# A change to a kernel

A Trainium2 kernel in raw Bass. Each change is traced through the code before it is run; then its result is given, and at the end why.

## The inputs

From the reference program:

~~~python
D_MODEL = 1024
BATCH = 1
SEQ = 1024
DEPTH = 1
DEC_BATCH = 8
DEC_SEQ = 16
PAST_LEN = 256
CHUNK = 64
HGRN_BLOCK = CHUNK // 4
A_HEADS = 4
A_DK = 128
A_DV = 128
A_WIDTH = A_HEADS * A_DV
B_WIDTH = D_MODEL // 2
CONV_W = 3
D_FF = 2816
N_IN = 4 * A_WIDTH + 3 * B_WIDTH
EPS = 1e-6
kernel_name = 'hybrid_hgrn2_shortconv_convffn_stream_step'
_drawn_inputs = setup_inputs
def setup_inputs(seed: int = 0) -> dict:
    key = jax.random.key(seed)
    ks = jax.random.split(key, 32)
    D = D_MODEL
    def nrm(k, shape, scale):
        return jax.random.normal(k, shape, jnp.float32) * scale
    return {
        'x_prompt': nrm(ks[0], (BATCH, SEQ, D), 1.0),
        'x_sample': nrm(ks[1], (DEC_BATCH, DEC_SEQ, D), 1.0),
        'state_hgrn': nrm(ks[2], (DEPTH, DEC_BATCH, A_HEADS, A_DK, A_DV), 0.5),
        'state_conv': nrm(ks[3], (DEPTH, DEC_BATCH, CONV_W - 1, B_WIDTH), 1.0),
        'state_ffn_conv': nrm(ks[4], (DEPTH, DEC_BATCH, CONV_W - 1, D_FF), 1.0),
        'c_prompt': nrm(ks[5], (BATCH, D), 1.0),
        'c_sample': nrm(ks[6], (DEC_BATCH, D), 1.0),
        'w_ada': nrm(ks[7], (DEPTH, D, 6 * D), 0.5 * D ** -0.5),
        'b_ada': nrm(ks[8], (DEPTH, 6 * D), 0.02),
        'g_pre_mix': 1.0 + nrm(ks[9], (DEPTH, D), 0.05),
        'g_post_mix': 1.0 + nrm(ks[10], (DEPTH, D), 0.05),
        'g_pre_ffn': 1.0 + nrm(ks[11], (DEPTH, D), 0.05),
        'g_post_ffn': 1.0 + nrm(ks[12], (DEPTH, D), 0.05),
        'w_in': nrm(ks[13], (DEPTH, D, N_IN), D ** -0.5),
        'hgrn_lb_logits': nrm(ks[14], (DEPTH, A_WIDTH), 1.0),
        'hgrn_norm': 1.0 + nrm(ks[15], (DEPTH, A_DV), 0.05),
        'w_pa': nrm(ks[16], (DEPTH, A_WIDTH, D), A_WIDTH ** -0.5),
        'conv_w': nrm(ks[17], (DEPTH, CONV_W, B_WIDTH), CONV_W ** -0.5),
        'w_pb': nrm(ks[18], (DEPTH, B_WIDTH, D), B_WIDTH ** -0.5),
        'w_bgate': nrm(ks[19], (DEPTH, D, 2 * D), D ** -0.5),
        'w_o': nrm(ks[20], (DEPTH, D, D), D ** -0.5),
        'w_up': nrm(ks[21], (DEPTH, D, 2 * D_FF), D ** -0.5),
        'ffn_conv_w': nrm(ks[22], (DEPTH, CONV_W, D_FF), CONV_W ** -0.5),
        'w_down': nrm(ks[23], (DEPTH, D_FF, D), D_FF ** -0.5),
    }
def setup_inputs(seed=0):
    import zlib
    import numpy as np
    out = dict(_drawn_inputs(seed))
    spreads = {}
    factors = {'state_hgrn': 8.0, 'g_post_mix': 3.64, 'g_post_ffn': 4.1, 'hgrn_norm': 5.395}
    for name, (base, spread) in spreads.items():
        noise = np.random.default_rng([zlib.crc32(name.encode()), seed]).standard_normal(out[name].shape)
        drawn = base * np.exp(spread * noise) if base else spread * noise
        out[name] = __import__('jax').numpy.asarray(drawn.astype(out[name].dtype))
    for name, factor in factors.items():
        out[name] = (out[name] * factor).astype(out[name].dtype)
    return out
~~~

## The kernel

This version passes the check below. Parts that the changes do not touch are left out, as marked.

~~~python
from contextlib import ExitStack
import concourse.bass as bass
from concourse import mybir
P = 128
F32 = mybir.dt.float32
F32R = mybir.dt.float32r
U32 = mybir.dt.uint32
ALU = mybir.AluOpType
ACT = mybir.ActivationFunctionType
NEG_HUGE = -3.0e38
LN_FLOOR = 2.0 ** -63
EPS = 1e-6
class Link:
    def __init__(self, eng, sem, base=0):
        self.eng, self.sem, self.base, self.n = eng, sem, base, 0
    def __call__(self, ins):
        self.n += 1
        ins.then_inc(self.sem, 1)
        self.eng.wait_ge(self.sem, self.base + self.n)
def build_trunk(nc, io):
    NP_, D = io["x_prompt"].shape[1:]
    NB, LS = io["x_sample"].shape[:2]
# ... lines 23 to 26 left out
    T = NP_ + NB * LS
    KD = D // P
    KF = DFF // P
    KB = BW // P
    NT = T // P
    NPT = NP_ // P
    NG, G = 3, T // 3
    C = NB + 1
    HALF = D // 2
# ... lines 36 to 45 left out
    def sem(name):
        if name.startswith(("ws_", "late_")):
            if name not in kept:
                kept[name] = nc.alloc_semaphore(name)
            return kept[name]
        if name not in sems:
            sems[name] = nc.alloc_semaphore(f"{name}_part{parts[0]}")
        return sems[name]
# ... lines 54 to 61 left out
    def sb(ctx, name, shape, dt=F32, side="left"):
        return ctx.enter_context(nc.sbuf_tensor(name, shape, dt, side=side))
    def pb(ctx, name, shape):
        return ctx.enter_context(nc.psum_tensor(name, shape, F32))
# ... lines 66 to 68 left out
    SLOTS = 2
# ... lines 70 to 85 left out
        def load(self, sp, u, s, src, raw=None):
# ... lines 87 to 110 left out
        def product(self, pe, u, s, k, moving, bank, between=None):
# ... lines 112 to 130 left out
    with top:
# ... lines 132 to 148 left out
        M = sb(top, "middle", [P, KD, T])
# ... lines 150 to 175 left out
        def conv3_steps(dve, link, U, Us, y, w):
            ys = y[:, NP_:].rearrange("p (b t) -> p b t", t=LS)
            def step(out, u, n, d):
                tap = u[..., d:d + n]
                if d == 0:
                    link(dve.tensor_scalar(out, tap, w[0], None, ALU.mult))
                else:
                    link(dve.scalar_tensor_tensor(out, tap, w[d], out, ALU.mult, ALU.add))
            return [lambda out=out, u=u, n=n, d=d: step(out, u, n, d)
                    for out, u, n in ((y[:, 0:NP_], U[:, :], NP_), (ys, Us[:, :, :], LS)) for d in range(3)]
        def conv3(dve, link, U, Us, y, w):
            for step in conv3_steps(dve, link, U, Us, y, w):
                step()
# ... lines 189 to 221 left out
        with ctx:
# ... lines 223 to 230 left out
            stat = sb(ctx, "stat", [P, NT, 4])
# ... lines 232 to 398 left out
            def qfi_vector(dve):
# ... lines 400 to 462 left out
                for hd in range(H):
                    i, s = hd // 2, hd % 2
                    z, step = groups(ps[s]), [by_group(f[:, :]) for f in ft]
# ... lines 466 to 488 left out
            def qfi_tensor(pe):
# ... lines 490 to 530 left out
                def first_products():
                    def part(s, g, j):
                        a, b = PASSES[j]
                        for kt in range(KD):
                            if s == 0 and j == 0:
                                pe.wait_ge(sem("h_hi"), g * KD + kt + 1)
                            last = pe.matmul(ps[s][:, g, 0:G], ws.halves[:, s, a, kt * P:(kt + 1) * P],
                                             h[:, b, kt, piece(g)], start=(j == 0 and kt == 0),
                                             stop=(j == 1 and kt == KD - 1))
                        return last
# ... lines 541 to 583 left out
        S = sb(rec, "state", [P, HW])
# ... lines 585 to 634 left out
        def chunk_dve(dve, x, u, s, tok, levels, state_update, at_level):
# ... lines 636 to 658 left out
            for l in range(levels):
# ... lines 660 to 662 left out
                half = lambda ap: ap.rearrange("p (n t) -> p n t", t=hh)
# ... lines 664 to 739 left out
        nothing = lambda l: None
# ... lines 741 to 843 left out
        def g_tensor(pe):
# ... lines 845 to 875 left out
            for n in range(H):
                def between(run):
                    step = steps.get(n * 9 + run)
# ... lines 879 to 884 left out
        U = sb(rec, "conv_in", [P, 2 + NP_])
        Us = sb(rec, "conv_in_samples", [P, NB, 2 + LS])
# ... lines 887 to 1047 left out
        def ring_vector(dve):
# ... lines 1049 to 1090 left out
            def state(c):
                dve.wait_ge(sem("p_st"), c + 1)
                dve.wait_ge(sem("p_o"), c + 1)
                for hd in range(H):
                    dve.scalar_tensor_tensor(head(S, hd), head(S, hd), RL[:, c % 2, 0, (hd + 1) * P - 1:(hd + 1) * P],
                                             head(px, hd), ALU.mult, ALU.add).then_inc(sem("p_state"), 1)
# ... lines 1097 to 1279 left out
        gated = sb(mix_bufs, "gated", [P, T])
# ... lines 1281 to 1312 left out
        def mix_scalar(act):
            act.wait_ge(sem("p_state"), H * CHUNKS)
            for k in range(H):
                for g in range(NG):
                    act.wait_ge(sem(f"ring{g}"), H + 3 * k + 3)
                act.activation(branch[:, 0, k, :], TM[:, k, :], ACT.Copy).then_inc(sem("branch_hi"), 1)
            act.activation(SG, SG, ACT.Silu).then_inc(sem("silu_g"), 1)
            for n, (_, _, u0) in enumerate(HALVES):
                if n == 1:
                    ws.arrived(act, u0 - 1, 1)
                    act.wait_ge(sem("readout_gated"), H)
                    for k in range(H):
                        act.activation(branch[:, 0, k, :], Q[:, k, :], ACT.Copy).then_inc(sem("branch_hi"), 1)
# ... lines 1326 to 1329 left out
        def mix_vector(dve):
# ... lines 1331 to 1336 left out
            for n, (_, _, u0) in enumerate(HALVES):
# ... lines 1338 to 1347 left out
                def second_half(j):
# ... lines 1349 to 1351 left out
                    for g in range(NG):
                        part = slice(g * G, (g + 1) * G)
# ... lines 1354 to 1424 left out
        y_rows, y_sample_rows = token_rows("y_prompt", "y_sample")
# ... lines 1426 to 1430 left out
        HK = KD // 2
        TB = sb(late, "h_combined", [P, 2, 3, HK, G], F32R, "right")
        wsum = sb(late, "wup_combined", [P, 4, 2, HK * P], F32R, "right")
        wup_raw = sb(late, "wup_raw", [P, 2, KD * P], side="right")
        U = sb(late, "gate_in", [P, 2 + NP_], side="right")
# ... lines 1436 to 1443 left out
        with ctx:
# ... lines 1445 to 1455 left out
            WHOLE = 6
# ... lines 1457 to 1469 left out
            gate = [room[:, n * D:(n + 1) * D] for n in range(2)]
            gated = [room[:, (2 + n) * D:(3 + n) * D] for n in range(2)]
            small = room[:, 4 * D:]
            Us = small[:, 0:NB * (2 + LS)].rearrange("p (b t) -> p b t", t=2 + LS)
            fw, stat = small[:, 160:163], small[:, 192:192 + NT * 5].rearrange("p (t n) -> p t n", n=5)
# ... lines 1475 to 1487 left out
            A11, A12, A21, A22 = range(4)
            S1, S2, S3, S4 = range(4)
            B_full = {(i, j): M[:, i * HK:(i + 1) * HK, j * G:(j + 1) * G] for i in range(2) for j in range(2)}
# ... lines 1491 to 1493 left out
            T_halves = [TB[:, :, 0], TB[:, :, 1], TB[:, :, 2], block_of_h(0, 1)]
            T_full = [B_full[0, 0], B_full[1, 1], B_full[0, 1], B_full[1, 0]]
# ... lines 1496 to 1504 left out
            Xo = [wide[:, (4 + n) * D:(5 + n) * D] for n in range(5)]
            hidden_slots = [TB[:, :, n // HK, n % HK] for n in range(3 * HK)]
# ... lines 1507 to 1510 left out
            def out_slot(t):
                return (po2[:, 0:2], po2[:, 2:5:2], po2[:, 6:8], po2[:, 3:6:2])[t % 4]
            def history_psum(n):
                return out_slot(3)[0:HISTORY[n][0].shape[1], n // 4, (n % 4) * P:(n % 4 + 1) * P]
            with nc.Block() as block:
                @block.sync
                def _(sp):
# ... lines 1518 to 1549 left out
                    sp.wait_ge(sem("m_mm"), NT + 1)
# ... lines 1551 to 1566 left out
                    def down_weights(q):
                        if q >= 4:
                            sp.wait_ge(sem("wd_lo"), q - 3)
                        f = q % KF
                        sp.dma_start(wd_raw[q % 4], w_dn[f * P:(f + 1) * P, :]).then_inc(sem(f"wd_in{q % 4}"), 16)
                    def hidden_in(q):
# ... lines 1573 to 1575 left out
                        else:
                            sp.wait_ge(sem("down_mm"), q - len(hidden_slots) + 1)
                        sp.wait_ge(sem("ff_out"), 32 * (f + 1))
                        sp.dma_start(f32(hidden_slots[n]), hidden_scratch[:, :, f, r * G:(r + 1) * G].rearrange("n p t -> p n t")) \
                            .then_inc(sem(f"hidden_in{n}"), 16)
                    def x1_in(t):
                        if t >= len(Xo):
                            sp.wait_ge(sem(f"y_out{t - len(Xo)}"), 16)
                        sp.dma_start(Xo[t % len(Xo)], x1_scratch[t * P:(t + 1) * P, :]).then_inc(sem(f"x1_in{t}"), 16)
                    def y_out(t):
                        sp.wait_ge(sem("y"), t + 1)
                        sp.dma_start(y_rows(t) if t < NPT else y_sample_rows, Xo[t % len(Xo)]).then_inc(sem(f"y_out{t}"), 16)
# ... lines 1588 to 1598 left out
                    for q in range(12, STEPS_DOWN):
                        if q == 14:
                            load_gate(sp, gate[0], 1, False, "gate_in")
                            load_gate(sp, gate[1], 1, True, "gate_in")
                            sp.wait_ge(sem("x1_out0"), 16 * (NPT // 2 + 1) + 1)
                            sp.wait_ge(sem("x1_out1"), 16 * (NPT // 2) + 1)
                            for t in range(len(Xo)):
                                x1_in(t)
                            for n, (src, dst) in enumerate(HISTORY):
# ... lines 1608 to 1610 left out
                        hidden_in(q)
                        if q in (KF + 15, 2 * KF + 15):
                            for t in range(3):
                                y_out(q // KF * 3 - 3 + t)
                        if q == KF + 18:
                            for t in range(5, 8):
# ... lines 1617 to 1627 stand in the diff
                        pool.wait_ge(sem("z_hi"), t + 1)
                        z = z_slot(s)
                        pool.tensor_tensor(z[:, 1], M[:, :, bass.ds(t * P, P)], f32(z[:, 0]), ALU.subtract) \
                            .then_inc(sem("z_lo"), 1)
                    def first_weights(n):
# ... lines 1633 to 1638 left out
                        pool.tensor_tensor(lo, source, f32(hi), ALU.subtract).then_inc(sem("first_lo"), 1)
                    def halves_of_tile(t):
                        tok = bass.ds(t * P, P)
                        pool.wait_ge(sem("mid_h"), t + 1)
# ... lines 1643 to 1645 left out
                        pool.tensor_tensor(h[:, 1, :, tok], M[:, :, tok], f32(h[:, 0, :, tok]), ALU.subtract) \
                            .then_inc(sem("mid_lo"), 1)
# ... lines 1648 to 1660 left out
                    def block_lo(n):
                        pool.wait_ge(sem("t_hi"), n + 1)
                        pool.tensor_tensor(T_halves[n][:, 1], T_full[n], f32(T_halves[n][:, 0]), ALU.subtract) \
                            .then_inc(sem("t_lo"), 1)
                    def tile_lo(f, a):
                        pool.wait_ge(sem(f"a{11 + a // 2 * 10 + a % 2}_hi"), f)
                        pool.tensor_tensor(wa[:, a, 1, :], wup_raw[:, a // 2, a % 2 * HK * P:(a % 2 + 1) * HK * P],
                                           f32(wa[:, a, 0, :]), ALU.subtract).then_inc(sem(f"a{11 + a // 2 * 10 + a % 2}_lo"), 1)
                    def sum_lo(f, n):
                        pool.wait_ge(sem(f"s{n + 1}_hi"), f)
                        pool.tensor_tensor(as_blocks(wsum[:, n, 1, :]), S_full[n], f32(as_blocks(wsum[:, n, 0, :])), ALU.subtract) \
                            .then_inc(sem(f"s{n + 1}_lo"), 1)
                    def p5_and_p7(f):
                        pool.wait_ge(sem("p5_snap"), f)
                        pool.wait_ge(sem("p7_snap"), f)
# ... lines 1676 to 1688 stand in the diff
                    for f in range(1, KF):
                        if f > 1:
                            tile_lo(f, A22)
                        if f + 1 < KF:
                            sum_lo(f + 1, S1)
                            sum_lo(f + 1, S2)
                            sum_lo(f + 1, S4)
                            tile_lo(f + 1, A11)
                            tile_lo(f + 1, A12)
                        p5_and_p7(f)
                        if f + 1 < KF:
                            sum_lo(f + 1, S3)
                            tile_lo(f + 1, A21)
                    for q in range(STEPS_DOWN):
                        slot = wd_slot(q)
                        pool.wait_ge(sem("wd_hi"), q + 1)
                        pool.tensor_tensor(slot[:, 1], wd_raw[q % 4].rearrange("p (a n) -> p a n", a=2), f32(slot[:, 0]),
                                           ALU.subtract).then_inc(sem("wd_lo"), 1)
                @block.scalar
                def _(act):
                    def z_hi(t, s):
                        act.activation(z_slot(s)[:, 0], M[:, :, bass.ds(t * P, P)], ACT.Copy).then_inc(sem("z_hi"), 1)
                    z_hi(0, 0)
                    for k in range(KD):
                        act.wait_ge(sem(f"late_wo_in{k}" if k < H else f"wo_in{k}"), 16)
# ... lines 1714 to 1720 stand in the diff
                            link(act.activation(mid_stat[:, at + 1:at + 2], mid_stat[:, at:at + 1], ACT.Ln, scale=1.0 / D,
                                                bias=eps[:, :]))
                            act.activation(mid_stat[:, at + 2:at + 3], mid_stat[:, at + 1:at + 2], ACT.Exp, scale=-0.5) \
                                .then_inc(sem("mid_rstd"), 1)
                        act.wait_ge(sem("mid_xT"), t + 1)
                        act.wait_ge(sem("m_mm"), t + 2)
                        link(act.activation(xn[s].rearrange("p (a n) -> p a n", a=2), m_slot(s), ACT.Square,
                                            accum_out=mid_stat[:, 0:1]))
# ... lines 1729 to 1734 stand in the diff
                        act.wait_ge(sem("mid_rstd"), t * 2 + 2)
                        act.activation(xn[s], X[:, s, :], ACT.Copy, scale=mid_stat[:, 6:7]).then_inc(sem("mid_xn"), 1)
                    with act.Fori(0, NPT // 2 - 1, 1) as i:
                        for s in range(2):
# ... lines 1739 to 1756 stand in the diff
                        if a < 2:
                            act.wait_ge(sem("d_gate"), f)
                        else:
                            act.wait_ge(sem("d_val"), f)
                            if a == A22 and f >= 2:
                                act.wait_ge(sem("p4"), f - 1)
                        act.activation(wa[:, a, 0, :], wup_raw[:, n, a % 2 * HK * P:(a % 2 + 1) * HK * P], ACT.Copy) \
                            .then_inc(sem(name + "_hi"), 1)
                    def sum_hi(f, n):
                        act.wait_ge(sem("s_made"), 4 * (f - 1) + (1, 3, 2, 4)[n])
                        if f >= 2:
                            act.wait_ge(sem(("p5", "p6", "p7", "p3")[n]), f - 1)
                        act.activation(as_blocks(wsum[:, n, 0, :]), S_full[n], ACT.Copy).then_inc(sem(f"s{n + 1}_hi"), 1)
                    def keep(name, f, bank):
                        act.activation(snap[name], pu[:, bank, 0:G], ACT.Copy).then_inc(sem(name + "_snap"), 1)
                    def third_gate(f):
                        act.wait_ge(sem("d_gate"), f + 1)
                        act.wait_ge(sem("conv_read"), f + 1)
                        act.activation(U[:, 2 + 2 * G:], pu[:, GATE2, 0:REST], ACT.Copy).then_inc(sem("gate_rows"), 1)
                        act.activation(Us[:, :, 2:], pu[:, GATE2, REST:G].rearrange("p (b t) -> p b t", t=LS), ACT.Copy) \
                            .then_inc(sem("gate_rows"), 1)
                    def silu(f):
                        act.wait_ge(sem("conv_read"), f + 2)
                        act.activation(y, y, ACT.Silu).then_inc(sem("gate_silu"), 1)
                    def ff_hi(f):
                        act.wait_ge(sem("ff_full"), 2 * f + 2)
                        if f == 0:
                            act.wait_ge(sem("x1_out0"), 16 * (NPT // 2 + 1) + 1)
                            act.wait_ge(sem("x1_out1"), 16 * (NPT // 2) + 1)
# ... lines 1786 to 1803 stand in the diff
                        ahead = f + 1 < KF
                        if f > 1:
                            tile_hi(f, A22)
                        act.wait_ge(sem("p1"), f)
# ... lines 1808 to 1818 stand in the diff
                        if f > 1:
                            act.wait_ge(sem("c21"), f - 1)
                        keep("u2", f, u2_bank(f))
                        if ahead:
                            sum_hi(f + 1, S2)
                        ff_hi(f - 1)
                        if ahead:
                            sum_hi(f + 1, S4)
                            tile_hi(f + 1, A11)
                        third_gate(f)
                        if ahead:
                            tile_hi(f + 1, A12)
                        act.wait_ge(sem("p7"), f)
                        keep("p7", f, C21)
                        if ahead:
                            sum_hi(f + 1, S3)
                            tile_hi(f + 1, A21)
                    def down_hi(q):
# ... lines 1837 to 1839 left out
                        elif q < len(WD_PLACES):
                            act.wait_ge(sem("p4"), KF - 1)
                        else:
                            act.wait_ge(sem("down_mm"), q - len(WD_PLACES) + 1)
                        act.activation(wd_slot(q)[:, 0], wd_raw[q % 4].rearrange("p (a n) -> p a n", a=2), ACT.Copy) \
# ... lines 1845 to 1853 stand in the diff
                            if half == 0:
                                act.sem_inc(sem("out_squared"), 1)
                                link(act.activation(stat[:, t, 2:3], stat[:, t, 0:1], ACT.Identity, scale=1.0 / D,
                                                    bias=eps[:, :]))
                        link(act.activation(stat[:, t, 3:4], stat[:, t, 1:2], ACT.Ln, scale=1.0 / D, bias=stat[:, t, 2:3]))
                        act.activation(stat[:, t, 4:5], stat[:, t, 3:4], ACT.Exp, scale=-0.5).then_inc(sem("out_rstd"), 1)
                    for q in range(3):
                        down_hi(q)
                    silu(KF - 1)
# ... lines 1863 to 1865 left out
                    for q in range(4, STEPS_DOWN):
                        down_hi(q)
                        if q == 6:
# ... lines 1869 to 1875 stand in the diff
                        out_rstd(t)
                @block.vector
                def _(dve):
                    for k in range(KD):
                        dve.wait_ge(sem("wo_hi"), k + 1)
                        dve.tensor_tensor(wo[:, 1, k, :], raw[k], f32(wo[:, 0, k, :]), ALU.subtract) \
                            .then_inc(sem("wo_lo"), 1)
                    def residual(u, s, sample):
# ... lines 1884 to 1893 left out
                        dve.tensor_tensor(flat(X[:, s, :]), flat(X[:, s, :]), m_slot(s), ALU.add).then_inc(sem("x1"), 1)
                    def modulate_tile(u, s):
# ... lines 1896 to 1901 left out
                        dve.tensor_tensor(out, out, sh, ALU.add).then_inc(sem("mid_h"), 1)
                    residual(0, 0, False)
                    residual(0, 1, False)
                    with dve.Fori(0, NPT // 2 - 1, 1) as i:
# ... lines 1906 to 1911 stand in the diff
                        dve.wait_ge(sem("mid_h"), t + 1)
                        dve.wait_ge(sem("mid_hi"), t + 1)
                        dve.tensor_tensor(h[:, 1, :, tok], last_full(t), f32(h[:, 0, :, tok]), ALU.subtract) \
                            .then_inc(sem("mid_lo"), 1)
                    def last_modulate(t, split):
# ... lines 1917 to 1925 left out
                        dve.wait_ge(sem("mid_lo"), SLOTS + split)
                        dve.tensor_tensor(view(out), view(src), sc, ALU.mult).then_inc(sem("mid_pT"), 1)
                        dve.wait_ge(sem("mid_pT"), t + 3)
                        dve.tensor_tensor(view(out), view(out), sh, ALU.add).then_inc(sem("mid_h"), 1)
                    last_modulate(NPT - 2, NPT - 2)
                    last_modulate(NPT - 1, NPT - 2)
# ... lines 1932 to 1948 stand in the diff
                        dve.wait_ge(sem("raw_in0"), 16 * f)
# ... lines 1950 to 1953 left out
                        free(S1)
                        dve.tensor_tensor(S_full[S1], blocks[A21], blocks[A22], ALU.add).then_inc(sem("s_made"), 1)
                        dve.wait_ge(sem("s_made"), 4 * f - 3)
                        free(S2)
                        dve.tensor_tensor(S_full[S2], S_full[S1], blocks[A11], ALU.subtract).then_inc(sem("s_made"), 1)
                        free(S3)
                        dve.tensor_tensor(S_full[S3], blocks[A11], blocks[A21], ALU.subtract).then_inc(sem("s_made"), 1)
                        dve.wait_ge(sem("s_made"), 4 * f - 2)
                        free(S4)
                        dve.tensor_tensor(S_full[S4], blocks[A12], S_full[S2], ALU.subtract).then_inc(sem("s_made"), 1)
                    def conv(f):
                        one = slice(f, f + 1)
                        link = Link(dve, sem("mlp_step"), f * STEPS)
                        dve.tensor_scalar(Us[:, :, 0:2].unsqueeze(3), fst[:, :, :, one], 1.0, None, ALU.mult) \
                            .then_inc(sem("history"), 1)
                        link(dve.tensor_scalar(fw[:, :].unsqueeze(2), fcw[:, :, one], 1.0, None, ALU.mult))
# ... lines 1970 to 1972 left out
                        else:
                            dve.wait_ge(sem("c11"), f)
# ... lines 1975 to 1981 stand in the diff
                            .then_inc(sem("conv_read"), 1)
# ... lines 1983 to 1992 left out
                    def ff_lo(f):
# ... lines 1994 to 1996 left out
                        dve.tensor_tensor(ff[:, 1, :], y, f32(ff[:, 0, :]), ALU.subtract).then_inc(sem("ff_lo"), 1)
                    def gate_first(f):
# ... lines 1999 to 2001 left out
                        dve.tensor_tensor(U[:, 2:2 + G], pu[:, C11, 0:G], snap["p1"], ALU.add).then_inc(sem("c11"), 1)
                    def gate_second(f):
                        dve.wait_ge(sem("p3"), f)
                        dve.wait_ge(sem("u2_snap"), f)
                        dve.tensor_tensor(U[:, 2 + G:2 + 2 * G], pu[:, C12, 0:G], snap["u2"], ALU.add).then_inc(sem("c12"), 1)
                    def value_second(f):
                        dve.wait_ge(sem("p57"), f)
                        dve.tensor_tensor(val[:, G:], pu[:, u2_bank(f), 0:G], snap["p5"], ALU.add).then_inc(sem("c22"), 1)
                    def value_first(f):
                        dve.wait_ge(sem("p4"), f)
                        dve.tensor_tensor(val[:, 0:G], pu[:, C21, 0:G], snap["u2"], ALU.add).then_inc(sem("c21"), 1)
                    dve.memset(U[:, 0:2], 0.0).then_inc(sem("u_zero"), 1)
# ... lines 2014 to 2016 left out
                    for f in range(1, KF):
# ... lines 2018 to 2022 left out
                            combine_weights(f + 1)
# ... lines 2024 to 2039 stand in the diff
                        dve.tensor_tensor(part(gated[t % 2], 0), out_slot(t)[:, 0, :], part(gate[t // NPT], 0), ALU.mult) \
                            .then_inc(sem("out_gated"), 1)
                        dve.wait_ge(sem("out_gated"), 2 * t + 2)
                        dve.wait_ge(sem("out_rstd"), t + 1)
                        dve.wait_ge(sem(f"x1_in{t}"), 16)
                        dve.scalar_tensor_tensor(Xo[t % len(Xo)], gated[t % 2], stat[:, t, 4:5], Xo[t % len(Xo)], ALU.mult,
                                                 ALU.add).then_inc(sem("y"), 1)
                @block.tensor
                def _(pe):
                    def out_product(t, s):
# ... lines 2050 to 2052 left out
                        for half in range(2):
# ... lines 2054 to 2058 left out
                        last.then_inc(sem("m_mm"), 1)
# ... lines 2060 to 2079 left out
                    last.then_inc(sem("m_mm"), 1)
# ... lines 2081 to 2088 left out
                    def first_up(s, g):
                        pe.wait_ge(sem("first_lo"), s + 1)
                        pe.wait_ge(sem("mid_lo"), SLOTS + 3 * (g + 1))
# ... lines 2092 to 2101 left out
                    pe.wait_ge(sem("x1"), NT)
                    first_up(1, 0)
                    pe.wait_ge(sem("mid_pT"), NPT + SLOTS)
                    first_up(1, 1).then_inc(sem("direct_g1"), 1)
                    first_up(0, 2).then_inc(sem("d_gate"), 1)
# ... lines 2107 to 2116 left out
                    for f in range(1, KF):
                        u2 = u2_bank(f)
                        weights_ready("a11", f)
                        if f == 1:
                            pe.wait_ge(sem("mid_pT"), NT + SLOTS)
                        if f >= 3:
                            pe.wait_ge(sem("c22"), f - 2)
                        block_product(wa[:, A11], block_of_h(0, 0), u2).then_inc(sem("p1"), 1)
# ... lines 2125 to 2129 left out
                        block_product(wa[:, A12], block_of_h(1, 0), C11).then_inc(sem("p2"), 1)
# ... lines 2131 to 2135 left out
                        block_product(wsum[:, S1], T_halves[0], C12).then_inc(sem("p5"), 1)
# ... lines 2137 to 2140 left out
                        block_product(wsum[:, S2], T_halves[1], u2, False).then_inc(sem("p6"), 1)
                        weights_ready("s4", f)
                        pe.wait_ge(sem("p5_snap"), f)
                        block_product(wsum[:, S4], block_of_h(1, 1), C12, False).then_inc(sem("p3"), 1)
                        pe.wait_ge(sem("gate_rows"), 2 * f)
                        block_product(wa[:, A11], block_of_h(0, 2), GATE2)
                        block_product(wa[:, A12], block_of_h(1, 2), GATE2, False).then_inc(sem("d_gate"), 1)
# ... lines 2148 to 2153 left out
                        block_product(wsum[:, S3], T_halves[2], C21).then_inc(sem("p7"), 1)
# ... lines 2155 to 2158 left out
                        block_product(wa[:, A22], block_of_h(1, 2), VAL2, False).then_inc(sem("d_val"), 1)
                        if f == 1:
# ... lines 2161 to 2171 stand in the diff
                                pe.wait_ge(sem("c12"), KF - 1)
                            elif t == 1:
                                pe.wait_ge(sem("gate_rows"), 2 * KF)
                            elif t == 2:
                                pe.wait_ge(sem("c22"), KF - 1)
                            elif t == 3:
# ... lines 2178 to 2190 stand in the diff
                            last = down(q, tile)
                        if q % KF < KF - 1:
                            last.then_inc(sem("down_mm"), 1)
                        else:
                            pe.wait_ge(sem("tile_mm"), q // KF * 3 + 3)
                            pe.sem_inc(sem("down_mm"), 1)
                        if q == 3:
                            pe.wait_ge(sem("conv_read"), KF + 1)
                            pe.wait_ge(sem("c21"), KF - 1)
                            pe.wait_ge(sem("ff_full"), 2 * KF)
# ... lines 2201 to 2209 stand in the diff
          "w_pa", "conv_w", "w_pb", "w_bgate", "w_o", "w_up", "ffn_conv_w", "w_down"]
def output_shapes(shape):
# ... lines 2212 to 2235 left out
~~~

## The check

Each version is built for the chip and then run in the instruction-level simulator with its race detector on. The run must end, and the outputs must be finite and agree with the reference within bounds. A version can fail by a data race, a semaphore race, a deadlock, NaN or inf, wrong values, a read of memory that it has not written, or a refusal by the build. The simulator fills memory that was never written with NaN and refuses most reads of bytes that still belong to an earlier tile.

## Change 1, to the kernel above

~~~diff
--- before.py
+++ after.py
@@ -1617,11 +1617,16 @@
                                 x1_in(t)
                         if q == 2 * KF + 18:
                             x1_in(8)
-                    for t in range(6, NT):
+                    for t in range(6, NPT):
                         y_out(t)
+                    for half in range(2):
+                        part = slice(half * HALF, (half + 1) * HALF)
+                        sp.wait_ge(sem("y"), NT + half)
+                        sp.dma_start(y_sample_rows[:, part], Xo[NPT % len(Xo)][:, part]).then_inc(sem(f"y_out{NPT}"), 16)
                     sp.wait_ge(sem("history_out"), 16 * len(HISTORY))
-                    for t in range(NT):
+                    for t in range(NPT):
                         sp.wait_ge(sem(f"y_out{t}"), 16)
+                    sp.wait_ge(sem(f"y_out{NPT}"), 32)
                 @block.gpsimd
                 def _(pool):
                     def z_lo(t, s):
@@ -1676,13 +1681,11 @@
                         pool.tensor_tensor(snap["p5"], snap["p5"], snap["p7"], ALU.add).then_inc(sem("p57"), 1)
                     block_lo(0)
                     block_lo(1)
+                    block_lo(2)
+                    for n in (S1, S2, S4, S3):
+                        sum_lo(1, n)
                     tile_lo(1, A11)
                     tile_lo(1, A12)
-                    sum_lo(1, S1)
-                    sum_lo(1, S2)
-                    sum_lo(1, S4)
-                    block_lo(2)
-                    sum_lo(1, S3)
                     tile_lo(1, A21)
                     tile_lo(1, A22)
                     block_lo(3)
@@ -1714,7 +1717,14 @@
                         act.activation(wo[:, 0, k, :], raw[k], ACT.Copy).then_inc(sem("wo_hi"), 1)
                     z_hi(1, 1)
                     act.preload_act_table_set("natural_log_exp_and_others")
-                    def norms(u, s, following):
+                    def block_hi(n):
+                        act.wait_ge(sem("t_made"), n + 1)
+                        if n == 0:
+                            act.wait_ge(sem("m_mm"), NT + 1)
+                        if n == 3:
+                            act.wait_ge(sem("direct_g1"), 1)
+                        act.activation(T_halves[n][:, 0], T_full[n], ACT.Copy).then_inc(sem("t_hi"), 1)
+                    def norms(u, s, following, meanwhile=None):
                         t = u * 2 + s
                         link = Link(act, sem("mid_norm"), t * 4)
                         def rstd(at):
@@ -1729,6 +1739,8 @@
                         rstd(0)
                         if following is not None:
                             z_hi(following, s)
+                        if meanwhile is not None:
+                            block_hi(meanwhile)
                         act.wait_ge(sem("x1"), t + 1)
                         link(act.activation(xn[s], X[:, s, :], ACT.Square, accum_out=mid_stat[:, 4:5]))
                         rstd(4)
@@ -1739,18 +1751,13 @@
                             norms(i, s, i * 2 + s + 2)
                     norms(NPT // 2 - 1, 0, NPT)
                     norms(NPT // 2 - 1, 1, None)
-                    norms(NPT // 2, 0, None)
+                    norms(NPT // 2, 0, None, 0)
                     for t in range(WHOLE, NT):
                         act.wait_ge(sem("mid_h"), t + 1)
                         act.activation(h[:, 0, :, t * P:(t + 1) * P], last_full(t), ACT.Copy).then_inc(sem("mid_hi"), 1)
+                        if t > WHOLE:
+                            block_hi(t - WHOLE)
                     act.preload_act_table_set("silu_and_others")
-                    def block_hi(n):
-                        act.wait_ge(sem("t_made"), n + 1)
-                        if n == 0:
-                            act.wait_ge(sem("m_mm"), NT + 1)
-                        if n == 3:
-                            act.wait_ge(sem("direct_g1"), 1)
-                        act.activation(T_halves[n][:, 0], T_full[n], ACT.Copy).then_inc(sem("t_hi"), 1)
                     def tile_hi(f, a):
                         name, n = f"a{11 + a // 2 * 10 + a % 2}", a // 2
                         act.wait_ge(sem(f"raw_in{n}"), 16 * f)
@@ -1786,18 +1793,14 @@
                         else:
                             act.wait_ge(sem("ff_out"), 32 * f)
                         act.activation(ff[:, 0, :], y, ACT.Copy).then_inc(sem("ff_hi"), 1)
-                    block_hi(0)
-                    block_hi(1)
-                    block_hi(2)
+                    for n in (S1, S2, S4, S3):
+                        sum_hi(1, n)
                     block_hi(3)
-                    act.wait_ge(sem("d_gate"), 1)
+                    tile_hi(1, A11)
+                    tile_hi(1, A12)
                     act.activation(U[:, 2:2 + 2 * G].rearrange("p (g t) -> p g t", t=G), pu[:, 0:2, 0:G], ACT.Copy) \
                         .then_inc(sem("first_gate"), 1)
                     third_gate(0)
-                    tile_hi(1, A11)
-                    tile_hi(1, A12)
-                    for n in (S1, S2, S4, S3):
-                        sum_hi(1, n)
                     tile_hi(1, A21)
                     tile_hi(1, A22)
                     for f in range(1, KF):
@@ -1808,11 +1811,14 @@
                         if f > 1:
                             act.wait_ge(sem("c11"), f - 1)
                         keep("p1", f, u2_bank(f))
-                        silu(f - 1)
+                        if f > 1:
+                            silu(f - 1)
                         act.wait_ge(sem("p5"), f)
                         if f > 1:
                             act.wait_ge(sem("c22"), f - 1)
                         keep("p5", f, C12)
+                        if f == 1:
+                            silu(0)
                         if ahead:
                             sum_hi(f + 1, S1)
                         act.wait_ge(sem("p6"), f)
@@ -1845,9 +1851,11 @@
                             .then_inc(sem("wd_hi"), 1)
                     link = Link(act, sem("out_norm"))
                     def out_rstd(t):
-                        act.wait_ge(sem("tile_mm"), t + 1)
+                        act.wait_ge(sem("last_half" if t == NT - 1 else "tile_mm"), 1 if t == NT - 1 else t + 1)
                         for half in range(2):
-                            if half:
+                            if half and t == NT - 1:
+                                act.wait_ge(sem("tile_mm"), NT)
+                            elif half:
                                 act.wait_ge(sem("out_gated"), 2 * t + 1)
                             link(act.activation(wup_raw[:, 0, half * HALF:(half + 1) * HALF], out_slot(t)[:, half, :], ACT.Square,
                                                 accum_out=stat[:, t, half:half + 1]))
@@ -1869,7 +1877,7 @@
                             act.wait_ge(sem("history_T"), 1)
                             for n, (src, _) in enumerate(HISTORY):
                                 act.activation(rows[0:src.shape[1], n, :], history_psum(n), ACT.Copy).then_inc(sem("history_rows"), 1)
-                        if q in (KF + 7, 2 * KF + 7):
+                        if q in (KF + 6, 2 * KF + 6):
                             for t in range(3):
                                 out_rstd(q // KF * 3 - 3 + t)
                     for t in range(6, NT):
@@ -1906,6 +1914,16 @@
                         for s in range(2):
                             modulate_tile(i, s)
                             residual(i + 1, s, False)
+                    b11, b12, b21, b22 = (B_full[n] for n in ((0, 0), (0, 1), (1, 0), (1, 1)))
+                    made = Link(dve, sem("t_step"))
+                    dve.wait_ge(sem("mid_lo"), SLOTS + 3)
+                    dve.wait_ge(sem("mid_h"), WHOLE)
+                    made(dve.tensor_tensor(b11, b12, b11, ALU.subtract))
+                    dve.sem_inc(sem("t_made"), 1)
+                    dve.wait_ge(sem("mid_lo"), SLOTS + WHOLE)
+                    made(dve.tensor_tensor(b12, b22, b12, ALU.subtract))
+                    made(dve.tensor_tensor(b22, b22, b11, ALU.subtract))
+                    dve.sem_inc(sem("t_made"), 2)
                     residual(NPT // 2, 0, True)
                     def low_half(t):
                         tok = slice(t * P, (t + 1) * P)
@@ -1932,17 +1950,9 @@
                     low_half(NPT - 2)
                     last_modulate(NPT, NPT - 1)
                     low_half(NPT - 1)
-                    low_half(NPT)
-                    b11, b12, b21, b22 = (B_full[n] for n in ((0, 0), (0, 1), (1, 0), (1, 1)))
-                    made = Link(dve, sem("t_step"))
-                    dve.wait_ge(sem("mid_lo"), SLOTS + WHOLE)
-                    made(dve.tensor_tensor(b11, b12, b11, ALU.subtract))
-                    dve.sem_inc(sem("t_made"), 1)
-                    made(dve.tensor_tensor(b12, b22, b12, ALU.subtract))
-                    made(dve.tensor_tensor(b22, b22, b11, ALU.subtract))
-                    dve.sem_inc(sem("t_made"), 2)
                     made(dve.tensor_tensor(b21, b21, b22, ALU.subtract))
                     dve.sem_inc(sem("t_made"), 1)
+                    low_half(NPT)
                     STEPS = 7
                     def combine_weights(f):
                         blocks = [as_blocks(wup_raw[:, a // 2, a % 2 * HK * P:(a % 2 + 1) * HK * P]) for a in range(4)]
@@ -1975,7 +1985,10 @@
                             dve.wait_ge(sem("c12"), f)
                             dve.wait_ge(sem("ff_lo"), f)
                         dve.wait_ge(sem("gate_rows"), 2 * f + 2)
-                        conv3(dve, link, U, Us, y, [fw[:, w:w + 1] for w in range(3)])
+                        for n, step in enumerate(conv3_steps(dve, link, U, Us, y, [fw[:, w:w + 1] for w in range(3)])):
+                            if f == KF - 1 and n == 3:
+                                value_second(f)
+                            step()
                         dve.tensor_scalar(nfs[:, :, :, one], Us[:, :, LS:].unsqueeze(3), 1.0, None, ALU.mult) \
                             .then_inc(sem("new_history"), 1)
                         dve.tensor_scalar(nfp[:, :, one], U[:, NP_:].unsqueeze(2), 1.0, None, ALU.mult) \
@@ -2024,16 +2037,36 @@
                         ff_lo(f - 1)
                         gate_second(f)
                         conv(f)
-                        value_second(f)
+                        if f < KF - 1:
+                            value_second(f)
                     value_first(KF - 1)
                     times_value(KF - 1)
                     ff_lo(KF - 1)
+                    def last_tile():
+                        t, part = NT - 1, lambda ap, half: ap[:, half * HALF:(half + 1) * HALF]
+                        for half in range(2):
+                            if half:
+                                dve.wait_ge(sem("tile_mm"), NT)
+                            else:
+                                dve.wait_ge(sem("out_squared"), NT)
+                            dve.tensor_tensor(part(gated[t % 2], half), out_slot(t)[:, half, :], part(gate[1], half), ALU.mult) \
+                                .then_inc(sem("out_gated"), 1)
+                        dve.wait_ge(sem("out_gated"), 2 * NT)
+                        dve.wait_ge(sem("out_rstd"), NT)
+                        dve.wait_ge(sem(f"x1_in{t}"), 16)
+                        for half in range(2):
+                            x = part(Xo[t % len(Xo)], half)
+                            dve.scalar_tensor_tensor(x, part(gated[t % 2], half), stat[:, t, 4:5], x, ALU.mult, ALU.add) \
+                                .then_inc(sem("y"), 1)
                     dve.wait_ge(sem("gate_in"), 16 * (1 + NB))
                     for t in range(NT):
                         part = lambda ap, half: ap[:, half * HALF:(half + 1) * HALF]
-                        dve.wait_ge(sem("tile_mm"), t + 1)
                         if t >= 2:
                             dve.wait_ge(sem("y"), t - 1)
+                        if t == NT - 1:
+                            last_tile()
+                            break
+                        dve.wait_ge(sem("tile_mm"), t + 1)
                         dve.tensor_tensor(part(gated[t % 2], 1), out_slot(t)[:, 1, :], part(gate[t // NPT], 1), ALU.mult) \
                             .then_inc(sem("out_gated"), 1)
                         dve.wait_ge(sem("out_squared"), t + 1)
@@ -2161,11 +2194,12 @@
                             pe.wait_ge(sem("t_lo"), 4)
                         pe.wait_ge(sem("p7_snap"), f)
                         block_product(wa[:, A22], T_halves[3], C21, False).then_inc(sem("p4"), 1)
-                    def down(q, tile):
+                    def down(q, tile, halves=(0, 1)):
                         f, n, t = q % KF, q % len(hidden_slots), q // KF * 3 + tile
                         weights, hidden = wd_slot(q), hidden_slots[n]
-                        pe.wait_ge(sem("wd_lo"), q + 1)
-                        pe.wait_ge(sem(f"hidden_in{n}"), 16 * (q // len(hidden_slots) + 1))
+                        if tile == 0:
+                            pe.wait_ge(sem("wd_lo"), q + 1)
+                            pe.wait_ge(sem(f"hidden_in{n}"), 16 * (q // len(hidden_slots) + 1))
                         if f == 0:
                             if t == 0:
                                 pe.wait_ge(sem("c11"), KF - 1)
@@ -2178,13 +2212,13 @@
                                 pe.wait_ge(sem("history_rows"), len(HISTORY))
                             else:
                                 pe.wait_ge(sem("out_gated"), 2 * (t - 3))
-                                pe.wait_ge(sem("out_rstd"), t - 3)
-                        for half in range(2):
+                                pe.wait_ge(sem("out_norm"), 4 * (t - 4) + 3)
+                        for half in halves:
                             for j, (a, b) in enumerate(PASSES):
                                 last = pe.matmul(out_slot(t)[:, half, :], hidden[:, a, tile * P:(tile + 1) * P], weights[:, b, half, :],
                                                  start=(f == 0 and j == 0), stop=(f == KF - 1 and j == 2))
                         if f == KF - 1:
-                            last.then_inc(sem("tile_mm"), 1)
+                            last.then_inc(sem("tile_mm" if 1 in halves else "last_half"), 1)
                         return last
                     for q in range(STEPS_DOWN - TAIL):
                         for tile in range(3):
@@ -2201,9 +2235,9 @@
                             for n, (src, dst) in enumerate(HISTORY):
                                 transposed = pe.transpose(history_psum(n), src, ident[:, :])
                             transposed.then_inc(sem("history_T"), 1)
-                    for tile in range(3):
+                    for tile, halves in ((0, (0, 1)), (1, (0, 1)), (2, (0,)), (2, (1,))):
                         for q in range(STEPS_DOWN - TAIL, STEPS_DOWN):
-                            down(q, tile)
+                            down(q, tile, halves)
         late.close()
 _ORDER = ["x_prompt", "x_sample", "state_hgrn", "state_conv", "state_ffn_conv", "c_prompt", "c_sample", "w_ada",
           "b_ada", "g_pre_mix", "g_post_mix", "g_pre_ffn", "g_post_ffn", "w_in", "hgrn_lb_logits", "hgrn_norm",
~~~

### Trace

**1. Hunks in order.**
- SP tail: `y_out` runs for tiles 6 and 7. Tile 8 leaves in two half DMAs behind `y` 9 and 10, both on `y_out8`, with a final wait of 32.
- Pool: `block_lo(2)` and the four `sum_lo(1, n)` move ahead of `tile_lo(1, A11)`.
- Act: `block_hi` moves up, is called inside `norms(4, 0)` for block 0, and after the hi parts of tiles 7 and 8 for blocks 1 and 2. The `sum_hi(1, n)` come before `block_hi(3)`. The explicit `d_gate` wait goes. `silu(0)` moves behind `keep("p5")`.
- `out_rstd(8)`: first wait is `last_half` 1, and half 1 waits `tile_mm` 9. The other calls shift from q = KF+7 to KF+6.
- DVE: `b11`, `b12`, `b22` are made before `residual(4, 0, True)`, and `b21` before `low_half(8)`. `value_second(21)` moves inside `conv(21)`. `last_tile` is new.
- PE: `down` takes `halves`, waits for operands only at tile 0, and uses `out_norm`. The tail runs tile 2 half by half.

**2. Output DMA counts.** Here NPT = 8, NT = 9, `len(Xo)` = 5. `y` gains one for each of tiles 0 to 7, then two, so 9 marks half 0 and 10 marks half 1 of tile 8. `Xo[NPT % 5]` is slot 3, the same as `Xo[t % 5]` for t = 8. The first DMA reads columns 0:512 while DVE writes 512:1024, which is disjoint. Two DMAs share `y_out8`, and an intermediate count would be ambiguous, but the only wait on it is the full 32. The SBUF side is sound.

**3. Early block sums: is M still being read?** The Fori modulates tiles 0 to 5, so `mid_h` is 6 after it. `b11` is rows 0:4 of tiles 0..2. Its overwrite follows `dve.wait_ge(sem("mid_lo"), SLOTS + 3)`, so Pool has finished tiles 0..2. It reads `b12` from tiles 3..5, complete by `mid_h` WHOLE. Writing `b12` and `b22` follows `mid_lo` 8, which covers tiles 3..5. `b22 - b11` uses the new `b11`, as before, with `made` linking each step. `b21` uses the new `b22` and raises `t_made` to 4. The values are unchanged. The place of `last_full(t)` is left out, but the old order already needed `b11` intact after all three last tiles.

**4. Can block 0 in `norms(4, 0)` block?** t = 8. Before it, act has passed `m_mm` 10, the same value `block_hi(0)` asks for. `t_made` 1 is issued by DVE before `residual(4, 0, True)`, and needs only Pool's low halves of tiles 0..2. DVE then waits `mid_lo` 8, for tiles 3 to 5 too; the printed wait of Pool is `mid_h`, already 6. Then `t_made` goes to 3. For t = 7 and 8, blocks 1 and 2 find it. No cycle is printed; the rest of `halves_of_tile` is left out.

**5. Removed `d_gate` wait.** It guarded act's read of `pu[:, 0:2, 0:G]`. `tile_hi(1, A11)` executes `act.wait_ge(sem("d_gate"), f)` with f = 1 before that read, so the guard remains. The `sum_hi(1, n)` now run before it. They write `wsum`, for which the printed code has no other user at f = 1, and wait on `s_made` 1, 3, 4, 2 in the order S1, S2, S4, S3. If DVE ran `conv(0)` before `combine_weights(1)`, act would stall there while `conv(0)` awaited `first_gate`. That order stands in lines 2014 to 2016, left out. Pool follows act's order: blocks 0 to 2, sums, tiles, block 3 last, with no printed return dependency.

**6. `silu(0)` after p5.** `conv(0)` raises `conv_read` to 2, which `silu(0)` awaits. The printed p1 and p5 products do not wait on `gate_silu`; some of their waits are left out. Nothing between overwrites `y`, since `conv(1)` waits `ff_lo` 1, which follows `silu(0)`.

**7. `value_second(21)` inside `conv(21)`.** It waits `p57` 21, made from the p5 and p7 snapshots. Act's `keep("p7")` follows `third_gate(21)`, which waits `conv_read` 22, raised by `conv(20)`. So it does not need `conv(21)`, and no cycle forms. It increments `c22`, not the link's semaphore, so the conv step counts stay at seven.

**8. `out_norm` in `down`.** Each `out_rstd` links half 0 Square, Identity, half 1 Square, Ln: four. For t = 4 the wait is 3, for t = 8 it is 19 = 4*4 + 3, exactly the half 1 Square of tile t-4. `out_gated` 2(t-3) covers both DVE reads. The slot reuse is closed. Issuing `out_rstd` at q = 28 instead of 29 makes its signals earlier and puts `down_hi(29)` behind it.

**9. PE tail.** Tile 0 runs all tail q first, so operand waits at tile 0 cover tiles 1 and 2. For tile 2, halves `(0,)` end with `last_half` 1. Halves `(1,)` end with `tile_mm` 9. While half 1 accumulates in bank 1 of `po2[:, 0:2]` (8 % 4 = 0), act and DVE may read half 0, bank 0. Those are different banks, so the overlap with PE is legal.

**10. Act against DVE on tile 8.** For t < 8 the two readers are interlocked. DVE reads half 1 and increments `out_gated`; act waits `out_gated` 2t+1 before its half 1 Square; DVE waits `out_squared` t+1 before half 0. Each bank has one reader at a time.

For t = 8, act squares half 0, raises `out_squared` to 9, does Identity, then:
`act.wait_ge(sem("tile_mm"), NT)`
and reads `out_slot(8)[:, 1, :]`. DVE waits `out_squared` 9, reads half 0, then:
`dve.wait_ge(sem("tile_mm"), NT)`
and reads `out_slot(t)[:, half, :]` with half = 1. Half 0 is ordered. Is half 1?

Act no longer waits for `out_gated`, and `out_squared` 9 was raised before act's half 1 Square. The one common event is PE's last matmul, and it releases both. They then read bank 1, 128 partitions, 512 columns, together. The Link on act and the `out_gated` 18 wait on DVE come after the reads.

The Trainium skill's PSUM page says that two engines on one bank and quadrant collide even when both only read, that ScalarE against VectorE reads raised PSUM_COLLISION in every execute, and that such readers mostly get wrong data. So this is a bank conflict, not a harmless shared read.

**11. Rest of `last_tile`.** `gated[0]` was last used by tile 6, covered by `y` 7. `stat[:, 8, 4:5]` follows `out_rstd` 9, and the residual follows `x1_in8`. Operands are one PSUM and one SBUF input, legal. Nothing here adds an order for bank 1.

**12. Weighing.** The early reorderings hold on the printed lines, with the DVE start order of step 5 unseen. The removed interlock on bank 1 for tile 8 is definite: one semaphore value releases both readers, with no edge between them. The likeliest result is a PSUM bank conflict reported in the last output tile. The doubt left is whether the detector counts two reads; otherwise the version should run to matching values.

Verdict before the run: it fails with a data race (chance of passing: 36 in 100).

### Result

The version failed with a data race.

~~~text
PsumBankConflict: PSUM bank conflict (core 0): Activation READ(p_down) and the earlier DVE READ(p_down) both use PSUM bank 1, partitions 0-31, and nothing orders them: the earlier instruction is DVE instruction #1030 and engine Activation is only synchronized with DVE instructions through #1026.
Prior Instruction I-10454 : DVE TensorTensor wait:S[tile_mm_part2]>=9 out=[dt.float32@q_set+2560:[[4608, 128], [1, 512]]] in=[dt.float32@p_down_set+512:[[4096, 128], [1, 512]], dt.float32@q_set+1536:[[4608, 128], [1, 512]]] op=AluOpType.mult  update:S[out_gated_part2]++1
Current Instruction I-9075 : ACT Activation wait:S[tile_mm_part2]>=9 out=[dt.float32@wup_raw_set+512:[[2048, 128], [1, 512]], dt.float32@q_set+4329:[[4608, 128], [1, 1]]] in=[dt.float32@p_down_set+512:[[4096, 128], [1, 512]], 0, 1, 0] func=ActivationFunctionType.Square  update:S[out_norm_part2]++1
~~~

## Trying a fix

Step 10 found this: Activation I-9075 and DVE I-10454 both wait only for `tile_mm` 9, then read `p_down` bank 1. One reader must wait for the other; holding DVE for `out_norm` 35, the half 1 Square, leaves act's statistics chain free.

~~~diff
--- before.py
+++ after.py
@@ -2048,4 +2048,5 @@
                             if half:
                                 dve.wait_ge(sem("tile_mm"), NT)
+                                dve.wait_ge(sem("out_norm"), 4 * (NT - 1) + 3)
                             else:
                                 dve.wait_ge(sem("out_squared"), NT)
~~~

Eight earlier calls give `out_norm` 32, and tile 8 adds half 0 Square, Identity and half 1 Square, so 35 puts the DVE read after act's. The Ln increment to 36 follows act's own wait for 35, so it does not race with the new wait. Act needs nothing from DVE's half 1 product, so no cycle forms. What remains is a fault in the half output DMAs, which the stop may have hidden. Chance of passing: 91 in 100.

The patched version passed the check.

The run confirms that holding DVE for `out_norm` 35 removes the conflict on bank 1; the half output DMAs pass too, though no run tested that hunk alone, and the patched version was not run on a chip. The patch cures the fault. It gives up only the overlap of the two half 1 reads of tile 8. The kept `tile_mm` wait adds nothing, since ACT's half 1 Square already follows it.

## Why change 1 failed

The rule, from the Trainium skill's PSUM page, is that two engines may not use one bank and quadrant together, reads included. A chip is harmed if the reads overlap: error 1004 and mostly wrong read data; that is likely here, not run. Before the change ACT waited `out_gated` 2t+1 for tile 8 as well, so its half 1 Square followed DVE's read of that half.

The trace in hindsight. The verdict was right, and step 10 decided it.

Recounted: `out_norm` 3 for t = 4 and 19 for t = 8 in step 8, the seven links of `conv` in step 7, and `y` 9 and 10 in step 2 all hold. Three side remarks are false, and none touches the verdict. Step 5 says that the printed code has no other user of `wsum` at f = 1, but Pool's `sum_lo(1, n)`, behind its `s{n + 1}_hi` wait, and PE's block products at f = 1 use it too. Step 5 also says that Pool follows ACT's order with block 3 last, but ACT runs `block_hi(3)` before `tile_hi(1, A11)`, while Pool runs `block_lo(3)` after all four `tile_lo`. Step 1 says that the other `out_rstd` calls shift from q = KF+7 to KF+6, but only those of tiles 0 to 5 shift (at KF+6 and 2*KF+6); tiles 6 and 7 stay in the loop at the end.

Step 5 (order of `conv(0)` and `combine_weights(1)`), step 3 (`last_full`), step 4 (rest of `halves_of_tile`) and step 6 (some PE waits) rested on left-out lines. The patched version keeps those reorderings and passes, so the check raises nothing against them. The doubt in step 12, whether two reads count as a conflict, is settled by the message.

To carry over. When a change releases ACT and DVE earlier on a PSUM tile, check for each bank and quadrant that both read that one reader still waits for the other's read, not only for the matmul. A shared producer count does not order the readers against each other, and two overlapping reads of one bank and quadrant by different engines already collide.
